# A change to a kernel

A Trainium2 kernel in raw Bass. Each change is traced through the code before it is run; then its result is given, and at the end why.

## The inputs

From the reference program:

~~~python
D_MODEL = 1024
BATCH = 1
SEQ = 128
DEPTH = 2
DEC_BATCH = 1
DEC_SEQ = 512
PAST_LEN = 128
GRID_W = 64
HEAD_DIM = 64
ATT_HEADS = 8
ATT_KV = 2
ATT_GROUP = ATT_HEADS // ATT_KV
WIN_HEADS = 8
WIN_KV = 2
WIN_GROUP = WIN_HEADS // WIN_KV
WINDOW = 128
Q_BLOCK = 128
ML_HEADS = 4
ML_DK = 64
ML_DV = 128
ML_CHUNK = 128
BRANCH_W = 512
N_BRANCH = 3
ROPE_THETA = 10000.0
AXIS_DIM = HEAD_DIM // 2
LN_EPS = 1e-6
RMS_EPS = 1e-6
F32 = jnp.float32
SPLIT_SIZES = (
    ATT_HEADS * HEAD_DIM, ATT_KV * HEAD_DIM, ATT_KV * HEAD_DIM, BRANCH_W,
    ML_HEADS * ML_DK, ML_HEADS * ML_DK, ML_HEADS * ML_DV, ML_HEADS * ML_DV,
    4 * ML_HEADS, BRANCH_W,
    WIN_HEADS * HEAD_DIM, WIN_KV * HEAD_DIM, WIN_KV * HEAD_DIM, BRANCH_W,
    N_BRANCH * D_MODEL,
)
N_IN = sum(SPLIT_SIZES)
kernel_name = 'hybrid_diffusion_prefix_trunk'
_drawn_inputs = setup_inputs
def setup_inputs(seed: int = 0) -> dict:
    key = jax.random.key(seed)
    ks = jax.random.split(key, 21)
    D = D_MODEL
    beta = (8.0 * DEPTH) ** -0.25
    def nrm(k, shape, scale=1.0):
        return jax.random.normal(k, shape, F32) * scale
    gate_bias_base = jnp.array([0.0, 3.0, 0.0, 3.0], F32)[None, :, None]
    return {
        'x_prompt': nrm(ks[0], (BATCH, SEQ, D)),
        'x_sample': nrm(ks[1], (DEC_BATCH, DEC_SEQ, D)),
        'cache_attn_k': nrm(ks[2], (DEC_BATCH, DEPTH, ATT_KV, PAST_LEN, HEAD_DIM)),
        'cache_attn_v': nrm(ks[3], (DEC_BATCH, DEPTH, ATT_KV, PAST_LEN, HEAD_DIM)),
        'cache_win_k': nrm(ks[4], (DEC_BATCH, DEPTH, WIN_KV, PAST_LEN, HEAD_DIM)),
        'cache_win_v': nrm(ks[5], (DEC_BATCH, DEPTH, WIN_KV, PAST_LEN, HEAD_DIM)),
        'state_mlstm_C': nrm(ks[6], (DEC_BATCH, DEPTH, 2, ML_HEADS, ML_DV, ML_DK), 0.1),
        'state_mlstm_n': nrm(ks[7], (DEC_BATCH, DEPTH, 2, ML_HEADS, ML_DK), 0.3),
        'state_mlstm_m': nrm(ks[8], (DEC_BATCH, DEPTH, 2, ML_HEADS)),
        'c': nrm(ks[9], (DEC_BATCH, D)),
        'c_ctx': nrm(ks[10], (D,)),
        'w_mod': nrm(ks[11], (DEPTH, D, 3 * D), 0.5 * D ** -0.5),
        'b_mod': nrm(ks[12], (DEPTH, 3 * D), 0.02),
        'w_in': nrm(ks[13], (DEPTH, D, N_IN), D ** -0.5),
        'qk_gain': 1.0 + nrm(ks[14], (DEPTH, 2, HEAD_DIM), 0.02),
        'sink_logit': nrm(ks[15], (DEPTH, WIN_KV, WIN_GROUP), 0.5),
        'mlstm_gate_bias': gate_bias_base + nrm(ks[16], (DEPTH, 4, ML_HEADS), 0.1),
        'w_branch': nrm(ks[17], (DEPTH, N_BRANCH, BRANCH_W, D), BRANCH_W ** -0.5),
        'w_out': nrm(ks[18], (DEPTH, D, D), beta * D ** -0.5),
        'ln_gain': 1.0 + nrm(ks[19], (DEPTH, D), 0.02),
        'ln_bias': nrm(ks[20], (DEPTH, D), 0.02),
    }
def setup_inputs(seed=0):
    import zlib
    import numpy as np
    out = dict(_drawn_inputs(seed))
    spreads = {}
    factors = {'cache_attn_k': 8.0,
     'cache_attn_v': 8.0,
     'cache_win_k': 8.0,
     'cache_win_v': 8.0,
     'state_mlstm_C': 8.0,
     'state_mlstm_n': 7.556,
     'state_mlstm_m': 7.739,
     'qk_gain': 2.736,
     'sink_logit': 64.0}
    for name, (base, spread) in spreads.items():
        noise = np.random.default_rng([zlib.crc32(name.encode()), seed]).standard_normal(out[name].shape)
        drawn = base * np.exp(spread * noise) if base else spread * noise
        out[name] = jnp.asarray(drawn.astype(out[name].dtype))
    for name, factor in factors.items():
        out[name] = (out[name] * factor).astype(out[name].dtype)
    return out
~~~

## The kernel

This version passes the check below. Parts that the changes do not touch are left out, as marked.

~~~python
from contextlib import ExitStack
import concourse.bass as bass
from concourse import mybir
F32 = mybir.dt.float32
F32R = mybir.dt.float32r
BF16 = mybir.dt.bfloat16
ALU = mybir.AluOpType
ACT = mybir.ActivationFunctionType
AX = mybir.AxisListType
P = 128
DEPTH = 2
D = 1024
KD = D // P
LT = 4
T = LT + 1
TOK = T * P
HD = 64
NH = 8
KV = 2
MH = 4
# ... lines 21 to 31 left out
BRANCH = {"A": 0, "B": 1, "C": 2}
MERGE_ORDER = ("A", "C", "B")
CHUNKS = [(0, 0), (1, 3), (0, 1), (1, 2), (0, 2), (1, 1), (0, 3), (1, 0), (0, LT), (1, LT)]
ROW0 = (0, 32)
GR = 36
GR_LO = 64
GR2 = GR_LO + GR
def mlstm_slots():
    slots = [[] for _ in range(4 * T)]
    for what, at in (("GB", (0, 1, 2, 4, 6, 8, 10, 12, 14, 16)), ("W", (3, 5, 7, 9)), ("CX", (12, 14)),
                     ("CS", (11, 13, 15, 17, 18, 19))):
        for m, n in enumerate(at):
            slots[n].append((what, m))
    return slots
SLOTS = mlstm_slots()
ORDER = [LT] + list(range(LT))
# ... lines 48 to 56 stand in the diff
    if branch == "A":
        return list(range(LT)) + [T]
    return [b for b in (t - 1, t, t + 1) if 0 <= b < LT] + [T]
class Pieces:
    def __init__(self):
        self.items = []
        self.first = {}
        self.chunk = {}
# ... lines 65 to 70 left out
    def add(self, key, matrix, blocks, *columns):
        self.first[key] = len(self.items)
        self.chunk[key] = blocks // 2
        for k in range(0, blocks, 2):
# ... lines 75 to 81 left out
            if key == ("A", "z"):
# ... lines 83 to 85 left out
class PsumPlan:
# ... lines 87 to 91 left out
    def take(self, key, *banks):
        before = sorted({self.last[b] for b in banks if self.last[b]})
        lead = banks[0]
        self.count[lead] += 1
        for b in banks:
            self.last[b] = (lead, self.count[lead])
        self.use[key] = (lead, self.count[lead], before)
# ... lines 99 to 101 left out
    def bank(self, key):
        return self.use[key][0]
def plan_layer():
    pieces, psum = Pieces(), PsumPlan()
    def modulation(c):
        pieces.add(("mod", c), "mod", KD, (c * HALF, HALF))
    for c in range(4):
        modulation(c)
        psum.take(("mod", c), c)
    psum.take("modT", 6)
    for t in range(T):
        b = 2 * (t % 3)
        psum.take(("xT", t), b, b + 1)
    pieces.add(("kv",), "in", KD, *((base + NH * HD, 2 * KV * HD) for base in (COL_A, COL_C)))
    for t in range(T):
        psum.roll(("kv", t))
    for br in MERGE_ORDER:
        if br != "B":
            base = COL_A if br == "A" else COL_C
            for name, col in (("q", 0), ("z", NH * HD + 2 * KV * HD)):
# ... lines 122 to 124 left out
                if name == "q":
                    for t in range(T + 1):
                        psum.roll((br, "kT", t))
# ... lines 128 to 130 left out
            for t in range(T):
                e = t % 2
                psum.take((br, "qT", t), 2 * e, 2 * e + 1)
                psum.take((br, "zT", t), 6 + e)
            for s in range(STEPS):
                if s == 0:
                    psum.take((br, "Sctx"), *((2, 3) if br == "A" else (1, 2)))
                if s < NL:
                    psum.take((br, "S", s), *((2 * (s % 2), 2 * (s % 2) + 1) if br == "A" else (s % 3,)))
# ... lines 140 to 149 stand in the diff
                    psum.take(("mod", 4 + s // KD), 6)
                v = s - PV_AFTER
                if 0 <= v < NL and v % (2 * LT) == 0:
                    psum.take((br, "O", v // (2 * LT)), 7 if br == "A" else 5)
            if br == "C":
                for i in range(4):
                    psum.roll(("gate", i))
        else:
# ... lines 158 to 169 left out
            psum.take(("B", "cols"), 5)
            psum.take(("B", "wcb"), 6)
            pieces.add(("B", "z"), "in", KD, (COL_B + COL_B_GATES + 4 * MH - COL_B, HALF))
            items = 0
            for n, slot in enumerate(SLOTS):
                if n < T:
                    psum.take(("B", "z", n), n)
                for item in slot:
                    psum.take(("B", *item), 5 + items % 3)
                    items += 1
            psum.take(("B", "ST", 0), 6, 7)
            for c in range(T):
                if c + 1 < T:
                    psum.take(("B", "ST", c + 1), *((4, 5) if c % 2 == 0 else (6, 7)))
                for d in range(2):
                    psum.take(("B", "ND", c, d), 2 * d, 2 * d + 1)
# ... lines 186 to 204 left out
def trunk_kernel(nc, x_prompt, x_sample, cache_attn_k, cache_attn_v, cache_win_k, cache_win_v,
# ... lines 206 to 209 left out
    pieces, psum = plan_layer()
    NP = len(pieces.items)
    ctx = ExitStack()
    with ctx:
# ... lines 214 to 235 left out
        ident = fixed("ident", [P, P], F32)
# ... lines 237 to 270 left out
        own = fixed("own", [P, 2 * MH], F32R)
# ... lines 272 to 293 left out
        pr = at("pr", [P, 3, T * P], F32, arena + 5120)
# ... lines 295 to 303 left out
        kT = at("kT", [P, KV, 2, TOK + P], F32R, arena + 67072)
# ... lines 305 to 322 left out
        pb = ctx.enter_context(nc.psum_tensor("pb", [P, 8, HALF], F32))
# ... lines 324 to 379 left out
        def wait_full(eng, key):
            lead, n, _ = psum.use[key]
# ... lines 382 to 385 left out
        def full(key):
            return bank_full[psum.bank(key)], 1
        def done(key):
            return bank_done[psum.bank(key)], 1
        def bank(key, second=0):
            return pb[:, psum.bank(key) + second, :]
# ... lines 392 to 411 left out
        def tile_cols(t):
            return slice(t * P, (t + 1) * P)
        @block.sync
        def _(sp):
# ... lines 416 to 419 left out
            with sp.Fori(0, DEPTH) as l:
# ... lines 421 to 506 left out
                for t in range(T):
# ... lines 508 to 511 left out
                    dst = y_prompt[0, :, :] if t == LT else y_sample[0, tile_cols(t), :]
# ... lines 513 to 520 left out
        def _(pool):
# ... lines 522 to 560 left out
        def _(pe):
# ... lines 562 to 564 left out
            with pe.Fori(0, DEPTH) as l:
                def acquire(key):
                    for lead, n in psum.use[key][2]:
                        pe.wait_ge(bank_done[lead], n)
                def modulation(n, k):
# ... lines 570 to 575 left out
                    mm = pe.matmul(pb[0:2, psum.bank(key), :], csil[:, k, :], raw[:, p % 3, k % 2, :],
                                   start=(k == 0), stop=(k == KD - 1))
                    if k == KD - 1:
                        mm.then_inc(*full(key))
                    elif k % 2:
                        mm.then_inc(mod_used, 1)
                def product(chunk, lhs, keys, width=HALF, tile_ready=None, after=None):
                    first, count = pieces.first[chunk], pieces.chunk[chunk]
                    for i in range(count):
                        piece = pieces.order[first + i]
                        pe.wait_ge(raw_used, piece + 1)
                        for t in range(T):
# ... lines 588 to 591 left out
                            dst = pb[:, psum.bank(keys[t]), 0:width]
                            for j in range(2):
                                k = 2 * i + j
                                for n, (a, w) in enumerate(((0, 0), (0, 1), (1, 0))):
                                    mm = pe.matmul(dst, lhs(a, k, t), wsp[:, piece % 2, w, j, 0:width],
                                                   start=(k == 0 and n == 0),
                                                   stop=(i == count - 1 and j == 1 and n == 2))
                            if i == count - 1:
                                mm.then_inc(*full(keys[t]))
                            elif t == T - 1:
                                mm.then_inc(split_used, 1)
# ... lines 603 to 610 left out
                def transpose_blocks(key, src, n, ready=None):
                    acquire(key)
                    for i in range(n):
                        b = psum.bank(key) + i // 4
                        mm = pe.transpose(pb[:, b, tile_cols(i % 4)], src(i), ident[:, :])
                    mm.then_inc(*full(key))
# ... lines 617 to 622 left out
                for i in range(2 * KD):
                    mm = pe.transpose(pb[:, 6, 2 * i:2 * i + 2], modrow[:, tile_cols(i)], ident[0:2, 0:2])
                mm.then_inc(*full("modT"))
# ... lines 626 to 628 left out
                project(("kv",), tile_ready=lambda t: pe.wait_ge(u_ready, t + 1))
                def gates():
                    for n in (4, 5):
                        wait_done(pe, ("mod", n))
                    for i in range(4):
                        acquire(("gate", i))
                        which, hf = i // 2, i % 2
                        pe.matmul(bank(("gate", i)), ident[0:2, which:which + 1].to_broadcast([2, P]),
                                  grow[:, hf * HALF:(hf + 1) * HALF], start=True, stop=True)\
                            .then_inc(*full(("gate", i)))
                def attention(br):
                    bi = 0 if br == "A" else 1
                    kv_of = kvt if br == "A" else kv2
                    project((br, "q"))
                    for t in range(T + 1):
                        pe.wait_ge(k_ready, bi * (T + 1) + t + 1)
                        transpose_blocks((br, "kT", t), lambda i: ks[:, t, i // 2, i % 2, :, :]
# ... lines 646 to 653 left out
                    for t in range(T + 1):
                        if t < T:
                            wait_done(pe, (br, "qT", t))
                        wait_done(pe, (br, "kT", t))
                    def scores_context():
                        acquire((br, "Sctx"))
                        b = psum.bank((br, "Sctx"))
                        for h in range(NH):
                            kv = h // (NH // KV)
                            for a in range(2):
                                mm = pe.matmul(pb[:, b + h // 4, tile_cols(h % 4)], qT[:, h, tile_cols(LT)],
                                               kT[:, kv, a, tile_cols(SLOT[LT])], start=(a == 0), stop=(a == 1))
                        mm.then_inc(*full((br, "Sctx")))
                    def scores(s):
                        h, t = UNITS[s]
                        kv = h // (NH // KV)
                        key = (br, "S", s)
                        acquire(key)
                        b = psum.bank(key)
                        q = qT[:, h, tile_cols(t)]
                        if br == "A":
                            for a in range(2):
                                for i in range(2):
                                    mm = pe.matmul(pb[:, b + i, 0:320], q, kT[:, kv, a, i * 320:(i + 1) * 320],
# ... lines 678 to 691 stand in the diff
                                           start=False, stop=(i == edge[-1][0]))
                        mm.then_inc(*full(key))
                    def probs_context():
                        pe.wait_ge(p_ready, bi * (NL + 1) + 1)
                        for i in range(2):
                            transpose_blocks((br, "PTctx", i), lambda n: prc[:, 4 * i + n, :], 4)
                    def probs_T(s):
                        h, t = UNITS[s]
                        g, u = s // 4, s % 4
                        n = len(key_blocks(br, t))
                        pe.wait_ge(p_ready, bi * (NL + 1) + s + 2)
                        acquire((br, "PT", s))
                        for i in range(min(n, 4)):
                            mm = pe.transpose(pb[:, psum.bank((br, "PT", s)), tile_cols(i)],
                                              pr[:, (s + 2) % 3, tile_cols(i)], ident[:, :])
                        mm.then_inc(*full((br, "PT", s)))
                        if n == 5:
                            if u == 0:
                                acquire((br, "P5", g))
                            mm = pe.transpose(pb[:, psum.bank((br, "P5", g)), tile_cols(u)],
                                              pr[:, (s + 2) % 3, tile_cols(4)], ident[:, :])
                            if u == 3:
                                mm.then_inc(*full((br, "P5", g)))
                    def values_context():
                        acquire((br, "Octx"))
                        wait_done(pe, (br, "PTctx", 1))
                        for h in range(NH):
                            kv, r = h // (NH // KV), slice((h % 2) * HD, (h % 2 + 1) * HD)
                            mm = pe.matmul(pb[r, psum.bank((br, "Octx")), tile_cols(h // 2)],
                                           kv_of[:, LT, 1, kv * HD:(kv + 1) * HD], pTc[:, h, :],
                                           start=True, stop=True)
                        mm.then_inc(*full((br, "Octx")))
                    def values(v):
                        g, part = v // 4, v % 4
                        j, hh = g // 2, g % 2
                        key = (br, "O", j)
                        if part == 0:
                            if hh == 0:
# ... lines 730 to 744 stand in the diff
                            for e in range(2):
                                h = 2 * j + e
                                kv, r = h // (NH // KV), slice(e * HD, (e + 1) * HD)
                                vs = slice(kv * HD, (kv + 1) * HD)
                                v_of = cached[:, bi, 1, vs] if b == T else kv_of[:, b, 1, vs]
# ... lines 750 to 757 stand in the diff
                            scores_context()
                        if s < NL:
# ... lines 760 to 767 stand in the diff
                            modulation(4 + s // KD, s % KD)
                        if 0 <= s - PV_AFTER < NL:
                            values(s - PV_AFTER)
                    if br == "C":
                        gates()
                def half(b):
                    return slice(b * HD, (b + 1) * HD)
                def mlstm():
# ... lines 776 to 778 left out
                    for i, cs in enumerate((slice(0, HALF), slice(HALF, TOK))):
                        acquire(("B", "gates", i))
                        for k in range(KD):
                            for n, (a, part) in enumerate(((0, 0), (0, 1), (1, 0))):
                                mm = pe.matmul(pb[:, psum.bank(("B", "gates", i)), 0:cs.stop - cs.start],
                                               gw[:, part, k, :], act_T[:, a, k, cs],
                                               start=(k == 0 and n == 0), stop=(k == KD - 1 and n == 2))
                        mm.then_inc(*full(("B", "gates", i)))
# ... lines 787 to 793 left out
                    def columns():
                        pe.wait_ge(rows_act, 4)
                        acquire(("B", "cols"))
                        acquire(("B", "wcb"))
                        for t in range(T):
                            b = psum.bank(("B", "cols") if t < LT else ("B", "wcb"))
                            for i, r in enumerate((rw, rb, rf)):
                                n = (t % LT * 3 + i) * GR
                                mm = pe.transpose(pb[:, b, n:n + GR], r[0:GR, tile_cols(t)], ident[0:GR, 0:GR])
                            if t == LT - 1:
                                mm.then_inc(*full(("B", "cols")))
                        for d in range(2):
                            last = r1[0:GR, (P - 1 if d == 0 else 0)::P]
                            for h in range(MH):
                                r = ROW0[d] + h
                                n = 128 + (2 * d + h // 2) * T
                                mm = pe.matmul(pb[half(h % 2), psum.bank(("B", "wcb")), n:n + T],
                                               ident[0:GR, r:r + 1].to_broadcast([GR, HD]), last,
                                               start=True, stop=True)
                        mm.then_inc(*full(("B", "wcb")))
                    def decay_rows(m):
# ... lines 815 to 822 left out
                        if m < 2:
                            for h in range(MH):
                                c = MH * d + h
                                mm = pe.matmul(pb[:, b, tile_cols(h)], own[0:GR2, c:c + 1].to_broadcast([GR2, P]),
                                               RX[0:GR2, tile_cols(LT)], start=False, stop=(h == MH - 1))
                        else:
                            c = m - 2
                            mm = pe.matmul(pb[:, b, :], own[0:GR2, c:c + 1].to_broadcast([GR2, P]),
                                           RX[0:GR2, 0:HALF], start=False, stop=True)
                        mm.then_inc(*full(key))
                    def query_decay(m):
# ... lines 834 to 838 left out
                        pe.matmul(bank(key), pick[0:GR2, m, :], R1X[0:GR2, :], start=True, stop=True)\
                            .then_inc(*full(key))
                    def state_update(n):
# ... lines 842 to 849 left out
                        for h in range(MH):
                            mm = pe.matmul(pb[half(h % 2), psum.bank(key), (h // 2) * 256:(h // 2) * 256 + w],
                                           kw[:, n, h * HD:(h + 1) * HD], v1[:, t, h, :], start=True, stop=True)
                        mm.then_inc(*full(key))
                    def final_state(d):
# ... lines 855 to 863 left out
                        pe.matmul(pb[0:1, b, 256:512], ones[:, 0:1], kw[:, n, :], start=True, stop=True)\
                            .then_inc(*full(key))
# ... lines 866 to 870 left out
                    def scores(c):
# ... lines 872 to 877 left out
                        for j in range(2):
                            for b in range(2):
                                mm = pe.matmul(pb[:, psum.bank(key) + b, tile_cols(j)], kTm[half(b), j, tile_cols(t)],
                                               qTm[half(b), j, tile_cols(t)], start=True, stop=True)
                        mm.then_inc(*full(key))
                    def outputs(c, d):
# ... lines 884 to 903 left out
                        for j in range(2):
                            for b in range(2):
                                mm = pe.matmul(pb[:, psum.bank(key) + b, j * 256:j * 256 + w],
# ... lines 907 to 937 left out
        def _(act):
# ... lines 939 to 951 left out
            with act.Fori(0, DEPTH) as l:
# ... lines 953 to 958 left out
                for t in range(T):
# ... lines 960 to 963 left out
                    src = pair(("xT", t), P)
# ... lines 965 to 976 left out
                def attention(br):
                    bi = 0 if br == "A" else 1
                    kv_of = kvt if br == "A" else kv2
                    def hi_part(i):
                        if br == "A":
                            p = pieces.first[("A", "z")] + i
                            wait_piece(act, p)
                            act.copy(wsp[:, pieces.order[p] % 2, 0, :, :], raw[:, p % 3, :, :]).then_inc(hi_by_act, 1)
# ... lines 985 to 987 left out
                    for t in range(T + 1):
                        src = kv_of[:, t, 0, :] if t < T else cached[:, bi, 0, :]
# ... lines 990 to 993 left out
                    for t in range(T):
# ... lines 995 to 997 left out
                        act.mul(tokq[:, t, :, 1, :], bank((br, "q", t)).rearrange("p (h d) -> p h d", h=NH),
                                1.0 if br == "A" else SCALE).then_inc(*done((br, "q", t)))
                    for t in range(T + 1):
                        wait_full(act, (br, "kT", t))
                        act.copy(kT[:, :, :, tile_cols(SLOT[t])].rearrange("p v a q -> p (v a) q"),
                                 bank((br, "kT", t)).rearrange("p (v q) -> p v q", v=4))\
                            .then_inc(*done((br, "kT", t)))
                    for t in range(T):
# ... lines 1006 to 1011 left out
                        act.copy(tokq[:, t, :, 0, :].bitcast(F32R), tokq[:, t, :, 1, :]).then_inc(q_hi, 1)
# ... lines 1013 to 1015 left out
                    for t in range(T):
                        wait_full(act, (br, "qT", t))
                        act.copy(qT[:, :, tile_cols(t)], pair((br, "qT", t), P)).then_inc(*done((br, "qT", t)))
                    wait_full(act, (br, "zT", T - 1))
                    def exponent_context():
                        act.wait_ge(nm_ready, bi * (NL + 1) + 1)
# ... lines 1022 to 1027 left out
                        ins.then_inc(*done((br, "Sctx")))
                    def exponent(s):
                        h, t = UNITS[s]
                        n = len(key_blocks(br, t)) * P
                        act.wait_ge(nm_ready, bi * (NL + 1) + s + 2)
                        if s >= 3:
                            wait_full(act, (br, "PT", s - 3))
                            if br == "A" and (s - 3) % 4 == 3:
                                wait_full(act, (br, "P5", (s - 3) // 4))
# ... lines 1037 to 1039 left out
                        if br == "C":
                            act.activation(sexp[:, s % 4:s % 4 + 1], sink[:, 0, h:h + 1], ACT.Exp,
                                           bias=nm[:, s % 4:s % 4 + 1]).then_inc(sink_done, 1)
                            dst, src = pr[:, (s + 2) % 3, 0:n], pb[:, b, 0:n]
                        else:
                            dst = pr[:, (s + 2) % 3, :].rearrange("p (a n) -> p a n", a=2)
                            src = pb[:, b:b + 2, 0:320]
                        act.activation(dst, src, ACT.Exp, bias=nm[:, s % 4:s % 4 + 1],
                                       accum_out=lsum[:, s % 4:s % 4 + 1]).then_inc(*done((br, "S", s)))
                    def evacuate_context():
                        for i in range(2):
                            key = (br, "PTctx", i)
                            wait_full(act, key)
                            act.copy(pTc[:, 4 * i:4 * i + 4, :], bank(key).rearrange("p (h q) -> p h q", q=P))\
                                .then_inc(*done(key))
                    def evacuate_PT(s):
                        h, t = UNITS[s]
                        g, u = s // 4, s % 4
                        key = (br, "PT", s)
                        blocks = key_blocks(br, t)
                        wait_full(act, key)
                        src = bank(key).rearrange("p (b q) -> p b q", q=P)
                        if u == 0 and g == 1:
                            wait_full(act, (br, "Octx"))
                        if u == 0 and g >= 2:
                            if g % 2:
                                wait_full(act, (br, "O", (g - 2) // 2))
                            else:
                                act.wait_ge(pv_group, bi * (GROUPS // 2) + (g - 2) // 2 + 1)
                        dst = pT[:, g % 2, :, u, :]
                        if br == "A":
                            act.copy(dst[:, 0:LT, :], src).then_inc(*done(key))
                            if u == 3:
                                key = (br, "P5", g)
                                wait_full(act, key)
# ... lines 1075 to 1084 stand in the diff
                        if s == 1:
# ... lines 1086 to 1093 stand in the diff
                            wait_done(act, (br, "Octx"))
                            act.copy(yT[:, 0, :, HALF:TOK], ytmp[:, :].rearrange("p (j q) -> p j q", j=4))\
                                .then_inc(y_hi, 1)
                        v = s - PV_AFTER - 1
                        if 0 < v <= NL and v % (2 * LT) == 0:
                            j = v // (2 * LT) - 1
                            wait_done(act, (br, "O", j))
                            act.copy(yT[:, 0, j, 0:HALF], ytmp[:, :]).then_inc(y_hi, 1)
                    if br == "C":
                        act.wait_ge(stored, 64)
                        for i in range(4):
                            wait_full(act, ("gate", i))
                            act.copy(gate_bc[:, i // 2, (i % 2) * HALF:(i % 2 + 1) * HALF], bank(("gate", i)))\
                                .then_inc(*done(("gate", i)))
                def mlstm():
                    for t in range(T):
                        wait_full(act, ("B", "qk", t))
                        src = bank(("B", "qk", t))
                        act.copy(tokqk[:, t, 0, :], src[:, 0:256])
                        act.mul(tokqk[:, t, 1, :], src[:, 256:512], SCALE).then_inc(*done(("B", "qk", t)))
# ... lines 1114 to 1117 left out
                    for t in range(T):
                        wait_full(act, ("B", "v", t))
                        act.copy(v1[:, t, :, 0:DV], bank(("B", "v", t)).rearrange("p (h d) -> p h d", h=MH))\
                            .then_inc(*done(("B", "v", t)))
                    for t in range(T):
                        wait_full(act, ("B", "qkT", t))
                        src = bank(("B", "qkT", t)).rearrange("p (a j q) -> p a j q", a=2, j=2)
                        act.copy(qTm[:, :, tile_cols(t)], src[:, 0])
                        act.copy(kTm[:, :, tile_cols(t)], src[:, 1]).then_inc(*done(("B", "qkT", t)))
                    act.wait_ge(rows_dve, 2)
                    act.copy(RX[0:GR, :], rg[0:GR, :]).then_inc(rx_hi, 1)
# ... lines 1129 to 1132 left out
                    act.copy(R1X[0:GR, :], r1[0:GR, 0:HALF]).then_inc(rx_hi, 1)
                    for t in range(T):
                        wait_full(act, ("B", "o", t))
                        act.activation(zo[:, t, :], bank(("B", "o", t)), ACT.Tanh, scale=0.5)\
                            .then_inc(*done(("B", "o", t)))
                    def decay(m):
# ... lines 1139 to 1143 left out
                        for i in range(LT):
                            t, h = (LT, i) if m < 2 else (i, (m - 2) % MH)
                            dst = emc[:, d, h, :] if m < 2 else em[:, d, h, t, :]
# ... lines 1147 to 1149 left out
                        ins.then_inc(*done(key))
# ... lines 1151 to 1160 left out
                    for c in range(T):
                        t = ORDER[c]
                        for d in range(2):
# ... lines 1164 to 1167 left out
                            for h in range(MH):
                                dst = (hs[:, t, :], t4)[d][:, tile_cols(h)]
                                b, j = h % 2, h // 2
                                ins = act.mul(dst, pb[:, psum.bank(key) + b, j * 256:j * 256 + DV], rdn[:, d, b, j:j + 1])
                            ins.then_inc(*done(key))
# ... lines 1173 to 1176 left out
                for bi, br in enumerate(MERGE_ORDER):
# ... lines 1178 to 1181 left out
                    for hf in range(2):
                        for t in range(T):
# ... lines 1184 to 1188 left out
                            act.activation(tg[:, t, :], bank((br, "G", hf, t)), ACT.Tanh, scale=0.5)\
                                .then_inc(*done((br, "G", hf, t)))
# ... lines 1191 to 1199 left out
        def _(dve):
# ... lines 1201 to 1210 left out
            with dve.Fori(0, DEPTH) as l:
# ... lines 1212 to 1240 left out
                src = bank("modT")[:, 0:4 * KD].rearrange("p (k w) -> p k w", w=2)
# ... lines 1242 to 1249 left out
                for t in range(T):
# ... lines 1251 to 1254 left out
                    src = pair(("xT", t), P)
# ... lines 1256 to 1262 left out
                def attention(br):
# ... lines 1264 to 1293 left out
                    for t in range(T + 1):
                        dve.wait_ge(k_hi, bi * (T + 1) + t + 1)
                        src = (kv_of[:, t, 0, :] if t < T else cached[:, bi, 0, :]).rearrange("p (v d) -> p v d", v=KV)
# ... lines 1297 to 1344 left out
                    for t in range(T):
                        dve.wait_ge(z_tanh, bi * T + t + 1)
                        dve.scalar_tensor_tensor(out=zt[:, t, :], in0=zt[:, t, :], scalar=1.0,
                                                 in1=bank((br, "z", t)), op0=ALU.add, op1=ALU.mult)\
                            .then_inc(*done((br, "z", t)))
                    for t in range(T):
                        wait_full(dve, (br, "zT", t))
                        dve.tensor_copy(zT[:, :, tile_cols(t)], bank((br, "zT", t)).rearrange("p (j q) -> p j q", j=4))\
                            .then_inc(*done((br, "zT", t)))
                    def maximum_context():
# ... lines 1355 to 1357 left out
                        src = pb[:, b:b + 2, :].rearrange("p b (h n) -> p (b h) n", n=P)
                        if br == "A":
                            dve.tensor_reduce(nmc[:, 0, :], src, AX.X, ALU.max, negate=True).then_inc(nm_ready, 1)
# ... lines 1361 to 1395 left out
                    def normalise(s):
                        h, t = UNITS[s]
                        n = len(key_blocks(br, t)) * P
                        o = slice(s % 4, s % 4 + 1)
                        if br == "C":
                            if s == NL - 1:
# ... lines 1402 to 1407 left out
                        p = pr[:, (s + 2) % 3, 0:n]
                        dve.tensor_scalar(p, p, rden[:, o], None, ALU.mult).then_inc(p_ready, 1)
                    def gate_context():
                        key = (br, "Octx")
                        wait_full(dve, key)
                        dve.scalar_tensor_tensor(out=ytmp[:, :].rearrange("p (j q) -> p j q", j=4),
                                                 in0=bank(key).rearrange("p (j q) -> p j q", j=4), scalar=0.5,
                                                 in1=zT[:, :, HALF:TOK], op0=ALU.mult, op1=ALU.mult)\
                            .then_inc(*done(key))
# ... lines 1417 to 1420 left out
                    def gate_out(j):
                        key = (br, "O", j)
                        wait_full(dve, key)
                        dve.wait_ge(y_ready, bi * T + j + 1)
                        dve.scalar_tensor_tensor(out=ytmp[:, :], in0=bank(key), scalar=0.5, in1=zT[:, j, 0:HALF],
                                                 op0=ALU.mult, op1=ALU.mult).then_inc(*done(key))
                    def y_lo(j):
                        dve.wait_ge(y_hi, bi * T + j + 2)
                        cs = slice(0, HALF)
                        dve.tensor_tensor(yT[:, 1, j, cs], ytmp[:, :], yT[:, 0, j, cs].bitcast(F32), ALU.subtract)\
                            .then_inc(y_ready, 1)
                    def gate_row(n):
                        dve.wait_ge(bgate_in, 16)
                        wait_full(dve, ("mod", n))
                        cs = slice((n - 4) * HALF, (n - 3) * HALF)
# ... lines 1436 to 1441 stand in the diff
                            maximum(s)
                        if s == 0:
# ... lines 1444 to 1454 stand in the diff
                            y_lo_context()
                        if 2 < v <= NL + 2 and (v - 2) % (2 * LT) == 0:
                            y_lo((v - 2) // (2 * LT) - 1)
                def mlstm():
                    wait_full(dve, ("C", "BR", 1, T - 1))
                    step(dve.memset(gw[:, :, :, :].rearrange("p a k n -> p (a k n)").bitcast(F32), 0.0))
                    for d in range(2):
# ... lines 1462 to 1478 left out
                    for i, cs in enumerate((slice(0, HALF), slice(HALF, TOK))):
# ... lines 1480 to 1482 left out
                        dve.tensor_scalar(rf[0:GR, cs], pb[64:64 + GR, b, 0:n], gbias[64:64 + GR, 0:1], None,
                                          ALU.add).then_inc(*done(("B", "gates", i)))
# ... lines 1485 to 1527 left out
                    dve.tensor_copy(CT[:, :, 0, :, 0:DV], bank(("B", "C0T")).rearrange("p (a j v) -> p a j v", a=2, j=2))\
                        .then_inc(*done(("B", "C0T")))
                    wait_full(dve, ("B", "cols"))
                    dve.tensor_copy(cols[:, 0:LT, :, :].rearrange("p t a r -> p (t a r)"),
                                    bank(("B", "cols"))[:, 0:LT * 3 * GR]).then_inc(*done(("B", "cols")))
# ... lines 1533 to 1535 left out
                    dve.tensor_copy(wcb[:, :, :].rearrange("p a t -> p (a t)"), pb[:, b, 128:128 + 4 * T])\
                        .then_inc(*done(("B", "wcb")))
# ... lines 1538 to 1547 left out
                    dve.tensor_copy(pick[:, :, :].rearrange("p m (b q) -> p (m b) q", b=2),
                                    own[:, :].bitcast(F32).unsqueeze(2).to_broadcast([P, 2 * MH, HD])).then_inc(pick_ready, 1)
# ... lines 1550 to 1646 left out
                for bi, br in enumerate(MERGE_ORDER):
# ... lines 1648 to 1651 left out
                    for hf in range(2):
                        cs = slice(hf * HALF, (hf + 1) * HALF)
                        for t in range(T):
# ... lines 1655 to 1657 left out
                            dst = merged[:, t, cs] if bi == 0 else mt[:, t % 2, :]
# ... lines 1659 to 1729 left out
    parts = [np.eye(P)]
    parts += [t.reshape(LT, P, HD).transpose(1, 0, 2).reshape(P, LT * HD) for t in tables]
    parts += masks
    return np.concatenate(parts, axis=1).astype(np.float32)
# ... lines 1734 to 1754 left out
~~~

## The check

Each version is built for the chip and then run in the instruction-level simulator with its race detector on. The run must end, and the outputs must be finite and agree with the reference within bounds. A version can fail by a data race, a semaphore race, a deadlock, NaN or inf, wrong values, a read of memory that it has not written, or a refusal by the build. The simulator fills memory that was never written with NaN and refuses most reads of bytes that still belong to an earlier tile.

## Change 1, to the kernel above

~~~diff
--- before.py
+++ after.py
@@ -48,9 +48,13 @@
 UNITS = [(2 * j + e, 2 * hh + i) for j in range(NH // 2) for hh in range(2) for e in range(2) for i in range(2)]
 NL = len(UNITS)
 GROUPS = NL // 4
-PV_AFTER = 6
+PT_AFTER = 3
+PV_AFTER = PT_AFTER + 4
 STEPS = NL + PV_AFTER + 3
 SLOT = {0: 0, 1: 1, 2: 2, 3: 3, T: LT, LT: T}
+def band(t):
+    own = [b for b in (t - 1, t, t + 1) if 0 <= b < LT]
+    return own, (1, 0) if t < 2 else (0, len(own))
 def key_blocks(branch, t):
     if t == LT:
         return [LT]
@@ -140,10 +144,11 @@
                 if s == 1:
                     for i in range(2):
                         psum.take((br, "PTctx", i), (4 if br == "A" else 3) + i)
-                if 2 <= s < NL + 2:
-                    psum.take((br, "PT", s - 2), (4 if br == "A" else 3) + s % 2)
-                    if br == "A" and (s - 2) % 4 == 0:
-                        psum.take((br, "P5", (s - 2) // 4), 6)
+                p = s - PT_AFTER
+                if 0 <= p < NL:
+                    psum.take((br, "PT", p), (4 if br == "A" else 3) + p % 2)
+                    if br == "A" and p % 4 == 0:
+                        psum.take((br, "P5", p // 4), 6)
                 if s == 3:
                     psum.take((br, "Octx"), 7)
                 if br == "C" and s in (0, KD):
@@ -678,14 +683,14 @@
                                                    start=(a == 0), stop=(a == 1))
                             mm.then_inc(*full(key))
                             return
-                        own = key_blocks(br, t)[:-1]
+                        own, (first, cached_at) = band(t)
                         n = len(own) * P
                         for a in range(2):
-                            pe.matmul(pb[:, b, n:n + P], q, kT[:, kv, a, tile_cols(SLOT[T])],
+                            pe.matmul(pb[:, b, tile_cols(cached_at)], q, kT[:, kv, a, tile_cols(SLOT[T])],
                                       start=(a == 0), stop=(a == 1))
-                        edge = [(own.index(k), m) for k, m in ((t - 1, 1), (t + 1, 2)) if k in own]
+                        edge = [(first + own.index(k), m) for k, m in ((t - 1, 1), (t + 1, 2)) if k in own]
                         for a in range(2):
-                            pe.matmul(pb[:, b, 0:n], q, kT[:, kv, a, own[0] * P:own[0] * P + n],
+                            pe.matmul(pb[:, b, first * P:first * P + n], q, kT[:, kv, a, own[0] * P:own[0] * P + n],
                                       start=(a == 0), stop=False)
                         for i, m in edge:
                             mm = pe.matmul(pb[:, b, tile_cols(i)], masks[:, 0, :], masks[:, m, :],
@@ -730,15 +735,16 @@
                                 acquire(key)
                             wait_done(pe, (br, "P5", g) if br == "A" else (br, "PT", 4 * g + 3))
                         if br == "A":
-                            parts = ((T,), (0,), (1,), (2, 3))[part]
+                            parts = ((T, 0, 1), (), (2, 3), ())[part]
                         else:
-                            parts = ((T,), (0,), (1,), (2,))[part]
+                            parts = ((T, 0), (), (1, 2), ())[part]
                         for i in parts:
                             lo, hi = 0, 2
                             if br == "A":
                                 b, place_of = i, (4 if i == T else i)
                             else:
-                                b, place_of = (T if i == T else i + hh), (3 if i == T else i)
+                                b = T if i == T else i + hh
+                                place_of = (0, 3)[hh] if i == T else i + 1 - hh
                                 if b < T:
                                     lo = max(b - 1 - 2 * hh, 0)
                                     hi = min(b + 2 - 2 * hh, 2)
@@ -750,8 +756,8 @@
                                 mm = pe.matmul(pb[r, psum.bank(key), (2 * hh + lo) * P:(2 * hh + hi) * P], v_of,
                                                pT[:, g % 2, place_of, 2 * e + lo:2 * e + hi, :]
                                                .rearrange("p u q -> p (u q)"),
-                                               start=(b == T), stop=(part == 3 and i == parts[-1]))
-                        if part == 3:
+                                               start=(b == T), stop=(part == 2 and i == parts[-1]))
+                        if part == 2:
                             mm.then_inc(*(full(key) if hh else (pv_group, 1)))
                     for s in range(STEPS):
                         if s == 0:
@@ -760,8 +766,8 @@
                             scores(s)
                         if s == 1:
                             probs_context()
-                        if 2 <= s < NL + 2:
-                            probs_T(s - 2)
+                        if 0 <= s - PT_AFTER < NL:
+                            probs_T(s - PT_AFTER)
                         if s == 3:
                             values_context()
                         if br == "C" and s < 2 * KD:
@@ -1075,10 +1081,9 @@
                                 act.copy(pT[:, g % 2, LT, :, :].rearrange("p u q -> p (u q)"), bank(key))\
                                     .then_inc(*done(key))
                         else:
-                            n = len(blocks) - 1
-                            i0 = blocks[0] - (1 if t >= 2 else 0)
-                            act.copy(dst[:, i0:i0 + n, :], src[:, 0:n, :])
-                            act.copy(dst[:, 3, :], src[:, n, :]).then_inc(*done(key))
+                            own, _ = band(t)
+                            i0 = 0 if t < 2 else own[0] - 1
+                            act.copy(dst[:, i0:i0 + len(blocks), :], src[:, 0:len(blocks), :]).then_inc(*done(key))
                     for s in range(STEPS):
                         if s == 0:
                             exponent_context()
@@ -1086,8 +1091,8 @@
                             evacuate_context()
                         if br == "C" and s < NL:
                             exponent(s)
-                        if 2 <= s < NL + 2:
-                            evacuate_PT(s - 2)
+                        if 0 <= s - PT_AFTER < NL:
+                            evacuate_PT(s - PT_AFTER)
                         if br == "A" and s < NL:
                             exponent(s)
                         if s == 5:
@@ -1436,6 +1441,9 @@
                         dve.tensor_tensor(grow[:, cs], pb[0:2, psum.bank(("mod", n)), :], grow[:, cs], ALU.add)\
                             .then_inc(*done(("mod", n)))
                     for s in range(STEPS):
+                        v = s - PV_AFTER
+                        if 0 < v <= NL and v % (2 * LT) == 0:
+                            gate_out(v // (2 * LT) - 1)
                         if s == 0:
                             maximum_context()
                         if s < NL:
@@ -1444,11 +1452,8 @@
                             normalise_context()
                         if br == "C" and s in (KD, 2 * KD):
                             gate_row(4 + s // KD - 1)
-                        v = s - PV_AFTER
                         if s == 4:
                             gate_context()
-                        if 0 < v <= NL and v % (2 * LT) == 0:
-                            gate_out(v // (2 * LT) - 1)
                         if 1 <= s < NL + 1:
                             normalise(s - 1)
                         if s == 6:
~~~

### Trace

1. The hunks, in order.
 - Constants: `PT_AFTER = 3`, and `PV_AFTER` goes from 6 to 7. A new `band(t)` returns the own blocks plus the first column place and the cached place.
 - Plan: `PT` and `P5` are taken at p = s - 3. The banks are 4/5 (A) or 3/4 (C), and 6 for `P5`.
 - PE `scores`, C: the cached block and the own blocks get new columns of the `S` bank.
 - PE `values`: the parts are regrouped, C gets new places in `pT`, and the last part is 2.
 - PE step loop: `probs_T(s - 3)`.
 - ACT `evacuate_PT`, C: one copy instead of two, issued at s - 3.
 - DVE: `gate_out` moves to the head of the step.

2. Does C's new column layout agree from the scores to the values?
 - t=0: own [0,1], first 1, cached 0. Score columns: cached 0:128, own 128:384. The copy has i0=0 and len(blocks)=3, so `pT` places are T→0, 0→1, 1→2.
 - t=1: own [0,1,2], places 1..3, columns up to 512, which fills the bank exactly.
 - t=2: own [1,2,3] at 0..2, cached at 3, i0=0.
 - t=3: own [2,3], score columns 0:256, cached 256:384. With i0=1 and length 3 the places are 1, 2, 3.
 - `values`, hh=0: `place_of` is 0 for T and i+1 for b=i. For b=2, lo=1 and hi=2, so only t=1 reads place 3, which it wrote.
 - `values`, hh=1: b=i+1, place i, T at 3. For b=1, lo=0 and hi=1, so only t=2 reads place 0. b=3 has lo=0 and hi=2, place 2.
 - Every place read has been written under the same meaning. Edge masks use `first + own.index(k)`, which follows the own columns.

3. Do the accumulation flags survive?
 - In `scores` the cached pair of matmuls ends before the own `start=(a == 0)`. The Trainium skill's PSUM page says such a start clears bits and leaves data, so the finished cached columns stay. The own columns then accumulate a=1 and the masks with bits set.
 - In `values`, T comes first with `start=(b == T)` for e=0 (rows 0:64) and e=1 (rows 64:128), which lie in different quadrants. At hh=1 the start clears the bits of the finished hh=0 columns, which receive no more matmuls.
 - Empty parts 1 and 3 issue nothing, and `mm` is used only at part 2. The flags hold.

4. Can the new delays deadlock?
 - `values(4g)` runs on PE at step 4g+7 and waits for the evacuation of PT 4g+3, which ACT does at step 4g+6.
 - `evacuate_PT(4g)` at step 4g+3 waits for group g-2, whose last part v=4(g-2)+2 is on PE at step 4g+1.
 - `gate_out(j)` at DVE step 8j+15 waits for O j, full at PE step 8j+13. Its `y_ready` target bi*T+j+1 comes from `y_lo(j-1)` at DVE step 8j+9.
 - The last `y_lo` has v = NL+2, so s = NL+9, and STEPS = NL+10 includes it.
 - Plan order and PE order both put PT before `Octx` at s=3. PT for p=0 still starts on bank 4 (A) or 3 (C). No cycle appears.

5. Is the `pr` slot still free when `exponent(s)` overwrites it? It writes slot (s+2)%3, the slot of unit s-3. The printed guard is `wait_full(act, (br, "PT", s - 3))`, with `P5` added only when `(s - 3) % 4 == 3`.
 - In C, n ≤ 4, so all reads of the slot are transposes covered by the PT increment. C closes.
 - In A, n = 5. `probs_T` issues four transposes, then `mm.then_inc(*full((br, "PT", s)))`, and after that a fifth transpose reading `pr[:, (s + 2) % 3, tile_cols(4)]`. That one increments only `if u == 3`.

6. What ordered the fifth transpose for u = 0, 1, 2 before the change? At the old distance 2, `probs_T(s-3)` ran at PE step s-1, ahead of `scores(s)`. `exponent(s)` waits `nm_ready` for s, which comes from the maximum over the scores of s. The Trainium skill states that matmuls start and complete in program order, so the scores' completion implied that the fifth transpose had finished.
 With distance 3 the PE loop issues `scores(s)` first and `probs_T(s - PT_AFTER)`, which is the same unit s-3, after it. That indirect order is gone.

7. By hand, branch A (first in `MERGE_ORDER`), s = 3.
 - PE: scores(3) into banks 2,3 with their increment; four transposes of unit 0 from pr slot 2, columns 0:512, into bank 4, PT increment; then acquire P5 0 and the transpose of slot 2 columns 512:640 into bank 6, no increment.
 - ACT: `evacuate_PT(0)` waits for PT 0 and copies bank 4. u=0, so no P5 wait. Then `exponent(3)` waits `nm_ready` (from scores 3) and PT 0; (0)%4 is not 3, so no P5 wait.
 - It writes `dst = pr[:, 2, :]` split as 2 by 320, hence columns 0:640, which include 512:640.
 - The PE read of 512:640 and the ACT write of the same bytes have no wait between them. The same holds for s = 4 and s = 5 (u = 1, 2). s = 6 (u = 3) is guarded by P5. A middle trip, s = 11, is unit 8 with u = 0: the extra waits in its evacuation concern group 0 values from PE step 9, too early to cover the transpose at step 11.

8. Could another wait close it?
 - DVE's normalise(s-3) precedes the transpose, so `p_ready` gives no order after it. `values_context` at PE step 3 follows the transpose, but ACT first waits on Octx at `evacuate_PT(4)`, step 7.
 - The copy of bank 4 makes ACT later in time, yet no increment issued after the fifth transpose is waited on. Three lines of `exponent` (1037 to 1039) are left out; the printed waits name exactly the P5 case for u = 3, so nothing printed closes the others.

9. Remaining place: `gate_out` ahead of `maximum(s)` only shifts DVE work, and its `ytmp` writes still follow `y_ready`. It closes.

10. Weighing: layout, flags and progress hold. The unordered pair on `pr` columns 512:640 in branch A occurs at s = 3 of the first layer on every schedule that the race detector examines, whatever the timing. The forecast is a data race between the fifth-block transpose on PE and the next exponential on ACT.

Verdict before the run: it fails with a data race (chance of passing: 9 in 100).

### Result

The version failed with a data race.

~~~text
RaceCondition: Single-core race (core 0)
WRITE(pr_110) without proper synchronization with prior op READ(pr_110) which is PE instruction #578, but this WRITE is only synchronized with PE instructions through #577.
Prior Instruction I-2071 :  PE Matmult wait:S[bank_done6]>=6 out=[dt.float32@pb_set+3072:[[4096, 128], [1, 128]]] in=[dt.float32@ident_55_set:[[128, 128], [1, 128]], dt.float32@pr_110_set+1792:[[1920, 128], [1, 128]]] start_tensor_calc=True stop_tensor_calc=True is_transpose=True tile_size=(128, 128) tile_position=(0, 0) 
Current Instruction I-6039 : ACT Activation wait:S[bank_full4]>=6 out=[dt.float32@pr_110_set+1280:[[1920, 128], [1, 640]], dt.float32@lsum_81_set+3:[[4, 128], [1, 1]]] in=[dt.float32@pb_set+1024:[[4096, 128], [512, 2], [1, 320]], dt.float32@nm_80_set+3:[[4, 128], [1, 1]], 1, 0] func=ActivationFunctionType.Exp  update:S[bank_done2]++1
~~~

## Trying a fix

Steps 5 to 7 already found this fault. PE #578 is the fifth transpose of unit 0, reading `pr` at 1792, column 512 of slot 2; ACT's write at 1280, 640 wide with `lsum` 3, is `exponent(3)`, whose `bank_full4` wait is the PT increment of #577. Issuing the fifth transpose ahead of that increment covers every unit.

~~~diff
--- before.py
+++ after.py
@@ -706,9 +706,4 @@
                         n = len(key_blocks(br, t))
                         pe.wait_ge(p_ready, bi * (NL + 1) + s + 2)
-                        acquire((br, "PT", s))
-                        for i in range(min(n, 4)):
-                            mm = pe.transpose(pb[:, psum.bank((br, "PT", s)), tile_cols(i)],
-                                              pr[:, (s + 2) % 3, tile_cols(i)], ident[:, :])
-                        mm.then_inc(*full((br, "PT", s)))
                         if n == 5:
                             if u == 0:
@@ -718,4 +713,9 @@
                             if u == 3:
                                 mm.then_inc(*full((br, "P5", g)))
+                        acquire((br, "PT", s))
+                        for i in range(min(n, 4)):
+                            mm = pe.transpose(pb[:, psum.bank((br, "PT", s)), tile_cols(i)],
+                                              pr[:, (s + 2) % 3, tile_cols(i)], ident[:, :])
+                        mm.then_inc(*full((br, "PT", s)))
                     def values_context():
                         acquire((br, "Octx"))
~~~

The PT increment now follows all five reads of the slot in PE order, so the wait in `exponent` covers columns 0:640 for every u. Counts stay the same. The new risk is progress: `acquire` of P5 g now precedes PT 4g, but it needs only the evacuation of unit 4g-1, which ACT issues one step earlier. Left-out lines may hide another race from the longer distance; the printed layouts and waits make that unlikely. Chance of passing: 88 in 100.

The patched version passed the check.

The run confirms that the new order removes the race and runs without a deadlock; the patched version was not run on a chip. It cures the fault. In branch A the copy out of bank 4 or 5 now also waits for the fifth transpose. The forecast's "it needs only the evacuation of unit 4g-1" is false for g = 0: `acquire` of P5 0 waits on earlier users of bank 6, such as `zT`.

## Why change 1 failed

An increment vouches for the matmuls up to its own and for none issued later. The Trainium skill's TensorE page says that matmuls start and complete in program order, so one increment after the last read is sound. Before the change, `scores(s)` came after the slot's fifth read, and `nm_ready` carried that order. On a chip nothing orders the failing version's read before the write either; the hazard is real, though the one transpose would likely finish first.

The trace in hindsight. The verdict before the run was right: step 5 found the unprotected read, and steps 6 and 7 showed which order the delay removed.

Step 8 rested partly on left-out lines of `exponent`; the failing result settles that they add no guard at s = 3. The patched version keeps the new column layout, value parts, delays and `gate_out` order, so the check found no fault in what steps 2, 3, 4 and 9 closed, though no run tested those hunks alone.

One detail of step 8 is false: ACT does not first wait on Octx at step 7, because `wait_done(act, (br, "Octx"))` already stands under `if s == 5:`. That wait comes after `exponent(5)`, so it guards none of the writes at s = 3, 4 and 5, and the step's conclusion holds.

In step 4 the source `y_lo(j-1)` holds only for j of 1 or more. For j = 0 no such call runs, and the target likely comes from `y_lo_context` at DVE step 6, whose body is left out; that is still ahead of step 15.

To carry over. When a pipeline stage is delayed past another on the same engine, list each buffer read issued after the increment that frees the buffer, and check whether the old issue order was the only thing protecting it.
